# A change to a kernel

A Trainium2 kernel in Tile. Each change is traced through the code before it is run; then its result is given, and at the end why.

## The inputs

From the reference program:

~~~python
D_MODEL = 1024
BATCH = 1
SEQ = 512
DEPTH = 1
PLE_DIM = 256
NORM_EPS = 1e-6
DA_HEADS = 4
DA_HEAD_DIM = 64
DA_V_DIM = 2 * DA_HEAD_DIM
DA_QK = DA_HEADS * 2 * DA_HEAD_DIM
DA_WIDTH = DA_HEADS * DA_V_DIM
DA_IN_WIDTH = 2 * DA_QK + DA_WIDTH
ROPE_THETA = 500000.0
ROT_DIM = DA_HEAD_DIM // 4
Q_BLOCK = 128
RW_HEAD = 64
RW_WIDTH = D_MODEL - DA_WIDTH
RW_HEADS = RW_WIDTH // RW_HEAD
DECAY_LORA = 64
AAA_LORA = 64
GATE_LORA = 128
RW_IN_WIDTH = 3 * RW_WIDTH + DECAY_LORA + AAA_LORA + GATE_LORA
RW_GN_EPS = 64e-5
IN_WIDTH = DA_IN_WIDTH + RW_IN_WIDTH
PEER_HEADS = 8
N_KEYS = 128
N_EXPERTS = N_KEYS * N_KEYS
PEER_TOPK = 16
PEER_QDIM = 256
PEER_HALF = PEER_QDIM // 2
TOKEN_BLOCK = 128
kernel_name = "hymba_diffattn_rwkv7_peer_block"
~~~

The reference program's inputs, by name, type and shape:

~~~text
x: float32 [1, 512, 1024]
p: float32 [1, 1, 512, 256]
positions: int32 [1, 512]
norm_mix_g: float32 [1, 1024]
w_in: float32 [1, 1024, 3328]
lam_q1: float32 [1, 64]
lam_k1: float32 [1, 64]
lam_q2: float32 [1, 64]
lam_k2: float32 [1, 64]
da_subln_g: float32 [1, 128]
rw_mu: float32 [1, 1792]
rw_w0: float32 [1, 512]
rw_w_up: float32 [1, 64, 512]
rw_a0: float32 [1, 512]
rw_a_up: float32 [1, 64, 512]
rw_g_up: float32 [1, 128, 512]
rw_k_k: float32 [1, 512]
rw_k_a: float32 [1, 512]
rw_r_k: float32 [1, 8, 64]
rw_ln_g: float32 [1, 512]
rw_ln_b: float32 [1, 512]
w_out: float32 [1, 1024, 1024]
norm_ffn_g: float32 [1, 1024]
peer_w_q: float32 [1, 1024, 2048]
peer_sub_keys: float32 [1, 8, 2, 128, 128]
peer_u: float32 [1, 16384, 1024]
peer_v: float32 [1, 16384, 1024]
norm_ple_g: float32 [1, 1024]
ple_gate_w: float32 [1, 1024, 1024]
ple_proj_w: float32 [1, 256, 1024]
norm_final_g: float32 [1024]
~~~

## The kernel

This version passes the check below. Parts that the changes do not touch are left out, as marked.

~~~python
import math
from contextlib import ExitStack
import numpy as np
import concourse.bass as bass
import concourse.tile as tile
from concourse import mybir
F32 = mybir.dt.float32
F32R = mybir.dt.float32r
F16 = mybir.dt.float16
I32 = mybir.dt.int32
U32 = mybir.dt.uint32
AF = mybir.ActivationFunctionType
OP = mybir.AluOpType
AX = mybir.AxisListType
PSUM = bass.MemoryType.PSUM
T = 512
D = 1024
NB = 4
KC = 8
RW0 = 1536
LORA0 = 3072
NEG = -3.0e38
MASK = -2.0 ** 127
EPS = 1e-6
LAM_INIT = 0.8 - 0.6 * math.exp(-0.3 * 0)
EXPH = math.exp(-0.5)
NKEY = 128
WEAVE = (0, (1, 1, 1, 1, 1, 1, 0, 0), (1, 1, 1, 1, 1, 1, 0, 0), (1, 1, 1, 1, 1, 1, 0, 0), (1, 1, 1, 1, 1, 1, 0, 0))
PACE = (0,0,2,2)
SUMJ = 3
MARK = "r"
DAP = 4
STEPS = 4
DA0 = (1, (0,))
PLE0 = (0, 1, 2, 3, 4, 5, 6, 7)
PLE1 = (1, (0,))
DA1 = (3, (0, 1))
def bcast_row(ap, n):
    return bass.AP(tensor=ap.tensor, offset=ap.offset, ap=[[0, 128], [1, n]])
def by_row(ap):
    return bass.AP(tensor=ap.tensor, offset=ap.offset, ap=[[512, 4], [2048, 32], [1, 512]])
class Kernel:
    def __init__(self, tc, a, dbg=None):
        self.tc, self.nc, self.a = tc, tc.nc, a
        self.dbg = dbg or {}
        self.flip = 0
    def debug(self, name, src, dst=None):
        if name in self.dbg:
            self.nc.sync.dma_start(self.a[name] if dst is None else dst, src)
    def setup(self, base, wp):
        nc = self.nc
        self.wp = wp
        self.ident = base.tile([128, 128], F32, name="ident")
        nc.gpsimd.memset(self.ident, 1.0)
        nc.gpsimd.affine_select(self.ident, self.ident, pattern=[[1, 128]], base=0, channel_multiplier=-1,
                                compare_op=OP.is_equal, fill=0.0)
        self.eps = base.tile([128, 1], F32, name="eps")
        nc.vector.memset(self.eps, EPS)
    def pool(self, ctx, name, bufs=1, **kw):
        if kw.get("space") != bass.MemoryType.DRAM:
            kw["reuse_waits"] = "tile"
        return ctx.enter_context(self.tc.tile_pool(name=name, bufs=bufs, **kw))
    def load_bcast(self, pool, name, n, **kw):
        t = pool.tile([128, n], F32, name="b_" + name, **kw)
        self.nc.sync.dma_start(t, bcast_row(self.a[name], n))
        return t
    def rsqrt(self, pool, x, cols, name):
        nc = self.nc
        half = pool.tile([128, cols], F32, name=name + "h")
        nc.vector.tensor_scalar(half, x, -0.5, None, op0=OP.mult)
        bits = pool.tile([128, cols], I32, name=name + "i")
        nc.vector.tensor_scalar(bits, x.bitcast(I32), 1, None, op0=OP.logical_shift_right)
        guess = pool.tile([128, cols], I32, name=name)
        nc.vector.tensor_scalar(guess, bits, -1.0, float(0x5F3759DF), op0=OP.mult, op1=OP.add)
        y, t = guess.bitcast(F32), bits.bitcast(F32)
        for _ in range(3):
            nc.vector.tensor_tensor(t, y, half, op=OP.mult)
            nc.vector.tensor_tensor(t, t, y, op=OP.mult)
            nc.vector.scalar_tensor_tensor(y, t, 1.5, y, op0=OP.add, op1=OP.mult)
        return y
    def rstd(self, pool, ss, n, eps, cols=1, name="rs"):
        r = pool.tile([128, cols], F32, name=name + "m")
        self.nc.vector.tensor_scalar(r, ss, 1.0 / n, eps, op0=OP.mult, op1=OP.add)
        return self.rsqrt(pool, r, cols, name)
    def behind(self, i, first):
        self.tc.add_manual_dep(i.ins, first.ins.name, mybir.DependencyInfo(
            mybir.DependencyClass.NoSync, mybir.DependencyReason.DATA), reason="order")
    def squares(self, scr, h, ss):
        self.behind(self.nc.scalar.activation(scr, h, AF.Square, accum_out=ss), self.last_hi)
    def rms(self, r, ss):
        nc = self.nc
        nc.scalar.activation(r, ss, AF.Sqrt, bias=self.eps, scale=1.0 / D)
        nc.vector.reciprocal(r, r)
    def split_later(self, hi, lo, src, eng=None, g=None):
        nc = self.nc
        eng = eng or nc.vector
        if g is not None and eng is nc.gpsimd:
            eng.tensor_scalar(src, src, g, None, op0=OP.mult)
            g = None
        self.last_hi = nc.scalar.activation(hi, src, AF.Copy, **({} if g is None else {"scale": g}))
        def rest():
            if g is None:
                self.last_lo = eng.tensor_tensor(lo, src, hi.bitcast(F32), op=OP.subtract)
            else:
                self.last_lo = eng.scalar_tensor_tensor(lo, src, g, hi.bitcast(F32), op0=OP.mult, op1=OP.subtract)
        return rest
    def split(self, *args, **kw):
        self.split_later(*args, **kw)()
    def transpose_split(self, psum, xn, hi, lo, t0=0, k_to=0, tag="tp"):
        nc = self.nc
        nk = xn.shape[1] // 128
        for k0 in range(0, nk, 4):
            kn = min(4, nk - k0)
            ps = psum.tile([128, 4, 128], F32, name="tps", tag=tag)
            for k in range(kn):
                nc.tensor.transpose(ps[:, k, :], xn[:, (k0 + k) * 128:(k0 + k + 1) * 128], self.ident)
            d = slice(k_to + k0, k_to + k0 + kn)
            self.split(hi[:, d, t0:t0 + 128], lo[:, d, t0:t0 + 128], ps[:, :kn, :])
    def fetch(self, src, pattern=None):
        raw = self.wp.tile([128, D], F32, name="wraw", tag="raw", bufs=3)
        n = 1
        for x in src.shape[1:]:
            n *= x
        self.nc.sync.dma_start(raw[:, :n] if len(src.shape) == 2 else
                               raw[:, :n].rearrange("p (k n) -> p k n", k=src.shape[1]), src)
        return raw[:, :n]
    def halves_of(self, n):
        whi = self.wp.tile([128, D], F32R, name="whi", tag="hi", bufs=2)
        wlo = self.wp.tile([128, D], F32R, name="wlo", tag="lo", bufs=2)
        return whi[:, :n], wlo[:, :n]
    def halves(self, raw, eng=None):
        whi, wlo = self.halves_of(raw.shape[1])
        self.split(whi, wlo, raw, eng)
        return whi, wlo
    def stream(self, w, c0, n, nk=KC, eng=None, g=None):
        for k in range(0, nk, 2):
            raw = self.fetch(w[k * 128:(k + 2) * 128, c0:c0 + n].rearrange("(k p) n -> p k n", k=2))
            if g is None:
                hi, lo = self.halves(raw, eng)
            else:
                hi, lo = self.halves_of(raw.shape[1])
            for j in range(2):
                s = slice(j * n, (j + 1) * n)
                if g is not None:
                    self.split(hi[:, s], lo[:, s], raw[:, s], eng, g[:, k + j:k + j + 1])
                yield k + j, hi[:, s], lo[:, s]
    def proj(self, *args, **kw):
        for _ in self.proj_steps(*args, **kw):
            pass
    def proj_steps(self, psum, hi, lo, w, c0, n, consume, nk=KC, eng=None, g=None, among={}):
        nc = self.nc
        accs = [psum.tile([128, 512], F32, name=f"acc{b}", tag="acc", bufs=4) for b in range(NB)]
        for k, whi, wlo in self.stream(w, c0, n, nk, eng, g):
            for step in among.get(k, ()):
                step()
            for b in range(NB):
                s = slice(b * 128, b * 128 + 128)
                o = accs[b][:, :n]
# ... lines 159 to 166 left out
    def resident(self, pool, w, ks, eng=None, g=None):
        out = []
        for k in ks:
            raw = self.fetch(w[k * 128:(k + 1) * 128, :])
            if k < 2:
                hi, lo = self.halves_of(raw.shape[1])
            else:
                hi = pool.tile([128, D], F32R, name=f"rhi{k}")
                lo = pool.tile([128, D], F32R, name=f"rlo{k}")
            self.split(hi, lo, raw, eng[k % len(eng)] if eng else None, None if g is None else g[:, k:k + 1])
            out.append((hi, lo))
        return out
    def proj_block(self, psum, hi, lo, w, consume, bufs=4):
        for e in range(2):
            self.proj_parts(psum, [(hi, lo, e)], w, [lambda ps: consume(e, ps)], bufs)
    def proj_parts(self, psum, parts, w, consumers, bufs=4):
        nc = self.nc
        outs = [psum.tile([128, 512], F32, name="accr", tag="acc", bufs=bufs) for _ in parts]
        for k, (whi, wlo) in enumerate(w):
            for o, (hi, lo, e) in zip(outs, parts):
                d = slice(512 * e, 512 * e + 512)
                hk, lk = (x[k // 4][:, k % 4] if isinstance(x, list) else x[:, k] for x in (hi, lo))
                nc.tensor.matmul(o, hk, whi[:, d], start=(k == 0), stop=False)
                nc.tensor.matmul(o, hk, wlo[:, d], start=False, stop=False)
                nc.tensor.matmul(o, lk, whi[:, d], start=False, stop=(k == len(w) - 1))
        for o, consume in zip(outs, consumers):
            consume(o)
    def mixer_consts(self, pool):
# ... lines 195 to 210 left out
        self.tri_le = pool.tile([128, 128], F32, name="tri_le")
        nc.gpsimd.memset(self.tri_le, -EXPH)
        same_chunk(self.tri_le, 0)
        self.tri_lt = pool.tile([128, 128], F32, name="tri_lt")
        nc.gpsimd.memset(self.tri_lt, -EXPH)
        same_chunk(self.tri_lt, 1)
        self.tri_gt = pool.tile([128, 128], F32, name="tri_gt")
        nc.gpsimd.memset(self.tri_gt, -EXPH)
        same_chunk(self.tri_gt, 2)
        full = self.p2("mask", [128, 2, 128])
        nc.gpsimd.memset(full, 1.0)
        same_chunk(full[:, 0, :], 1)
        same_chunk(full[:, 1, :], 0)
        self.mask2 = pool.tile([128, 2, 32], F32, name="mask2")
        for c in range(4):
            q = slice(32 * c, 32 * c + 32)
            nc.gpsimd.tensor_copy(self.mask2[q], full[q, :, q])
        self.chunk_ind = pool.tile([128, 4], F32, name="chunk_ind")
        nc.gpsimd.memset(self.chunk_ind, -EXPH)
        nc.gpsimd.affine_select(self.chunk_ind, self.chunk_ind, pattern=[[-32, 4]], base=0, channel_multiplier=1,
                                compare_op=OP.is_ge, fill=0.0)
        nc.gpsimd.affine_select(self.chunk_ind, self.chunk_ind, pattern=[[32, 4]], base=31, channel_multiplier=-1,
                                compare_op=OP.is_ge, fill=0.0)
        causal = self.p2("causal", [128, 128])
        nc.gpsimd.memset(causal, 0.0)
        nc.gpsimd.affine_select(causal, causal, pattern=[[-1, 128]], base=0, channel_multiplier=1,
                                compare_op=OP.is_ge, fill=MASK)
        self.causal, self.ident_r = (pool.tile([128, 2, 128], F32R, name=x) for x in ("causal_r", "ident_r"))
        for dst, src in ((self.causal, causal), (self.ident_r, self.ident)):
            both = self.p2("both", [128, 2, 128])
            for i in range(4):
                q, r = slice(64 * (i // 2), 64 * (i // 2) + 64), slice(64 * (i % 2), 64 * (i % 2) + 64)
                nc.sync.dma_start(both[q, i % 2, :], src[r, :])
            nc.gpsimd.tensor_copy(dst, both)
        self.w_up = pool.tile([65, 512], F32, name="w_up")
        nc.sync.dma_start(self.w_up[0:64, :], a["rw_w_up"])
        nc.sync.dma_start(self.w_up[64:65, :], a["rw_w0"])
        self.a_up = pool.tile([65, 512], F32, name="a_up")
        nc.sync.dma_start(self.a_up[0:64, :], a["rw_a_up"])
        nc.sync.dma_start(self.a_up[64:65, :], a["rw_a0"])
        self.k_k = self.load_bcast(pool, "rw_k_k", 512)
        self.k_a = self.load_bcast(pool, "rw_k_a", 512)
        self.r_k = self.load_bcast(pool, "rw_r_k", 512)
    def late_consts(self, pool):
        nc, a = self.nc, self.a
        self.g_up = pool.tile([128, 512], F32, name="g_up")
        nc.sync.dma_start(self.g_up, a["rw_g_up"])
        self.ln_g = self.load_bcast(pool, "rw_ln_g", 512)
        self.ln_b = self.load_bcast(pool, "rw_ln_b", 512)
        self.subln = self.load_bcast(pool, "da_subln_g", 128)
        nc.vector.tensor_scalar(self.subln, self.subln, 1.0 - LAM_INIT, None, op0=OP.mult)
    def lambdas(self, pool):
        nc, a = self.nc, self.a
        lam = pool.tile([128, 4, 64], F32, name="lam")
        for i, nme in enumerate(("lam_q1", "lam_k1", "lam_q2", "lam_k2")):
            nc.sync.dma_start(lam[:, i, :], bcast_row(a[nme], 64))
        e = pool.tile([128, 2], F32, name="lame")
        scr = pool.tile([128, 64], F32, name="lams")
        for i in range(2):
            nc.vector.scalar_tensor_tensor(scr, lam[:, 2 * i, :], 1.0, lam[:, 2 * i + 1, :], op0=OP.mult, op1=OP.mult,
                                           accum_out=e[:, i:i + 1])
        self.behind(nc.scalar.activation(e, e, AF.Exp), self.last_z)
        self.nlam = pool.tile([128, 1], F32, name="nlam")
        nc.vector.tensor_sub(self.nlam, e[:, 1:2], e[:, 0:1])
        nc.vector.tensor_scalar(self.nlam, self.nlam, -LAM_INIT, None, op0=OP.add)
    def rope_tables(self, pool, tmp):
        nc, a = self.nc, self.a
        n = NB * 8
        pi32 = tmp.tile([128, NB], I32, name="pi32")
        nc.sync.dma_start(pi32, a["positions"])
        pf = tmp.tile([128, NB], F32, name="posf")
        nc.vector.tensor_copy(pf, pi32)
        freq = tmp.tile([128, 8], F32, name="freq")
        inv = np.power(np.float32(500000.0), -np.arange(8, dtype=np.float32) * np.float32(2.0) / np.float32(16))
        for j in range(8):
            nc.vector.memset(freq[:, j:j + 1], float(inv[j]))
        ang = tmp.tile([128, NB, 8], F32, name="ang")
        nc.vector.tensor_tensor(ang, pf[:, :, None].to_broadcast([128, NB, 8]),
                                freq[:, None, :].to_broadcast([128, NB, 8]), op=OP.mult)
        x = ang.rearrange("p b j -> p (b j)")
        def f(name):
            return tmp.tile([128, n], F32, name=name)
        def parts(v, bits, k=3):
            out, rest = [], v
            for i in range(k - 1):
                m, ex = math.frexp(rest)
                q = math.ldexp(round(math.ldexp(m, bits)), ex - bits)
                out.append(q)
                rest -= q
            out.append(float(np.float32(rest)))
            return out
        MAGIC = 1.5 * 2.0 ** 23
        P = parts(2 * math.pi, 10, 4)
        def reduce(y, name):
            q = f(name + "q")
            nc.vector.tensor_scalar(q, y, 1.0 / (2 * math.pi), MAGIC, op0=OP.mult, op1=OP.add)
            nc.vector.tensor_scalar(q, q, MAGIC, None, op0=OP.subtract)
            for c in P:
                nc.vector.scalar_tensor_tensor(y, q, -c, y, op0=OP.mult, op1=OP.add)
        def high(y, step, name):
            h = f(name)
            m = MAGIC * step
            nc.vector.tensor_scalar(h, y, m, None, op0=OP.add)
            nc.vector.tensor_scalar(h, h, m, None, op0=OP.subtract)
            nc.vector.tensor_sub(y, y, h)
            return h
        x0 = f("x0")
        nc.vector.tensor_copy(x0, x)
        terms = []
        for step, nme in ((2.0 ** 20, "h2"), (2.0 ** 9, "h1")):
            h = high(x0, step, nme)
            c = parts(math.remainder(step, 2 * math.pi), 12)
            y = f(nme + "y")
            nc.vector.tensor_scalar(y, h, c[0] / step, None, op0=OP.mult)
            reduce(y, nme)
            for cc in c[1:]:
                nc.vector.scalar_tensor_tensor(y, h, cc / step, y, op0=OP.mult, op1=OP.add)
            terms.append(y)
        reduce(x0, "x0")
        for y in terms:
            nc.vector.tensor_add(x0, x0, y)
        reduce(x0, "xr")
        self.sin = pool.tile([128, NB, 8], F32, name="sin")
        self.cos = pool.tile([128, NB, 8], F32, name="cos")
        lim = 3.1415925
        nc.vector.tensor_scalar(x0, x0, lim, -lim, op0=OP.min, op1=OP.max)
        self.behind(nc.scalar.activation(self.sin.rearrange("p b j -> p (b j)"), x0, AF.Sin), self.last_z)
        w = f("xw")
        nc.vector.tensor_scalar(x0, x0, math.pi / 2, None, op0=OP.add)
        nc.vector.tensor_scalar(w, x0, math.pi, -2 * math.pi, op0=OP.is_gt, op1=OP.mult)
        nc.vector.tensor_add(x0, x0, w)
        nc.vector.tensor_scalar(x0, x0, lim, -lim, op0=OP.min, op1=OP.max)
        nc.scalar.activation(self.cos.rearrange("p b j -> p (b j)"), x0, AF.Sin)
    def p2(self, name, shape=(128, 512), dt=F32):
        return self.pages.tile(list(shape), dt, name=name, tag="p2", bufs=32)
    def p4(self, name, shape=(128, 1024), dt=F32):
        return self.pages.tile(list(shape), dt, name=name, tag="p4", bufs=12)
    def shift_group(self, rs, alloc, g0, n):
        nc = self.nc
        zs = {}
        zt = {}
        mu = self.p2("mu")
        nc.sync.dma_start(mu[:, :n], bcast_row(self.a["rw_mu"][:, g0:g0 + n], n))
        def consume(b, ps):
            zt[b] = self.p2("z")
            self.last_z = nc.scalar.activation(zt[b][:, :n], ps, AF.Copy, scale=rs[:, b:b + 1])
            if b == NB - 1:
                for x in range(NB):
                    shift(x)
        def shift(b):
            z, zp = zt[b], self.p2("zp")
            nc.sync.dma_start(zp[1:113, :n], z[0:112, :n])
            nc.sync.dma_start(zp[113:128, :n], z[112:127, :n])
            if b == 0:
                nc.vector.memset(zp[0:1, :n], 0.0)
            else:
                nc.sync.dma_start(zp[0:1, :n], zt[b - 1][127:128, :n])
            nc.gpsimd.tensor_tensor(zp[:, :n], zp[:, :n], z[:, :n], op=OP.subtract)
            nc.gpsimd.tensor_tensor(zp[:, :n], zp[:, :n], mu[:, :n], op=OP.mult)
            o = alloc()
            nc.gpsimd.tensor_tensor(o, z[:, :n], zp[:, :n], op=OP.add)
            zs[b] = o
        return zs, consume
    def rw_keys(self, ks):
        nc, sm, p2 = self.nc, self.small, self.p2
        nr = sm.tile([128, NB * 8], F32, name="knr", bufs=1)
        kks = []
        for b in range(NB):
            kk = p2("kk")
            self.behind(nc.vector.tensor_mul(kk, ks[b], self.k_k), self.last_lo)
            sq = p2("ksq")
            self.behind(nc.scalar.activation(sq, kk, AF.Square), self.last_hi)
            nc.vector.tensor_reduce(nr[:, b * 8:b * 8 + 8], sq.rearrange("p (h i) -> p h i", h=8), axis=AX.X, op=OP.add)
            kks.append(kk)
        nr = self.rsqrt(sm, nr, NB * 8, "knx")
        nc.vector.tensor_scalar(nr, nr, 1e12, None, op0=OP.min)
        for b, kk in enumerate(kks):
            kk3 = kk.rearrange("p (h i) -> p h i", h=8)
            nc.vector.tensor_tensor(kk3, kk3, nr[:, b * 8:b * 8 + 8, None].to_broadcast([128, 8, 64]), op=OP.mult)
        return kks
    def rw_prepare(self, b, psum, r, k, v, kk, lx, st):
        nc = self.nc
        ident, sm, p2, p4 = self.ident, self.small, self.p2, self.p4
        st["v"] = v
        nc.sync.dma_start(by_row(self.d_v[b]), v)
        self.behind(nc.scalar.activation(lx[:, 0:64], lx[:, 0:64], AF.Tanh), self.mark)
        self.behind(nc.scalar.activation(lx[:, 128:256], lx[:, 128:256], AF.Sigmoid), self.mark)
        pt = psum.tile([128, 3, 128], F32, name="ptl", tag="tp")
        nc.tensor.transpose(pt[0:64, 0, :], lx[:, 0:64], ident)
        nc.tensor.transpose(pt[0:64, 1, :], lx[:, 64:128], ident)
        nc.tensor.transpose(pt[:, 2, :], lx[:, 128:256], ident)
        lw = sm.tile([65, 2, 128], F32, name="lw")
        nc.vector.memset(lw[64:65, :, :], 1.0)
        nc.vector.tensor_copy(lw[0:64, :, :], pt[0:64, 0:2, :])
        st["lg"] = sm.tile([128, 128], F32, name="lg", bufs=NB)
        self.anchor = nc.vector.tensor_copy(st["lg"], pt[:, 2, :])
        p1 = psum.tile([128, 512], F32, name="plw", tag="mm")
        nc.tensor.matmul(p1, lw[:, 0, :], self.w_up, start=True, stop=True)
        sw = p2("sw")
        nc.scalar.activation(sw, p1, AF.Sigmoid)
        pa = psum.tile([128, 512], F32, name="pla", tag="mm")
        nc.tensor.matmul(pa, lw[:, 1, :], self.a_up, start=True, stop=True)
        aa = p2("aa")
        nc.scalar.activation(aa, pa, AF.Sigmoid)
        pc = psum.tile([128, 512], F32, name="pcum", tag="mm")
        nc.tensor.matmul(pc, self.tri_le, sw, start=True, stop=True)
        e_in, e_inv, e_ex, e_end = p2("e_in"), p2("e_inv"), p2("e_ex"), p2("e_end")
        nc.scalar.activation(e_in, pc, AF.Exp)
        nc.scalar.activation(e_inv, pc, AF.Exp, scale=-1.0)
        px = psum.tile([128, 512], F32, name="pex", tag="mm")
        nc.tensor.matmul(px, self.tri_lt, sw, start=True, stop=True)
        nc.scalar.activation(e_ex, px, AF.Exp)
        pr = psum.tile([128, 512], F32, name="prem", tag="mm")
        nc.tensor.matmul(pr, self.tri_gt, sw, start=True, stop=True)
        nc.scalar.activation(e_end, pr, AF.Exp)
        pp = psum.tile([128, 4, 4], F32, name="ppc", tag="tp")
        for m in range(4):
            nc.tensor.matmul(pp[:, m, :], sw[:, m * 128:(m + 1) * 128], self.chunk_ind, start=True, stop=True)
        st["pc"] = sm.tile([128, 4, 4], F32, name="pcc", bufs=NB)
        nc.scalar.activation(st["pc"], pp, AF.Exp)
        yield
        ka = p2("ka")
        nc.vector.scalar_tensor_tensor(ka, aa, 1.0, self.k_a, op0=OP.subtract, op1=OP.mult)
        k2 = k
        nc.vector.scalar_tensor_tensor(k2, ka, 1.0, k, op0=OP.add, op1=OP.mult)
        al, rt = e_ex, e_in
        nc.vector.scalar_tensor_tensor(al, kk, -1.0, e_ex, op0=OP.mult, op1=OP.mult)
        nc.sync.dma_start(self.d_xg[b][:, 0:512], al)
        nc.vector.tensor_mul(rt, r, e_in)
        self.anchor = nc.vector.tensor_mul(aa, aa, kk)
        yield
        be, kt = p2("be"), p2("kt")
        nc.vector.tensor_mul(be, aa, e_inv)
        nc.vector.tensor_mul(kt, k2, e_inv)
        bon = e_inv
        nc.vector.tensor_mul(bon, r, k2)
        nc.vector.tensor_mul(bon, bon, self.r_k)
        st["bonus"] = sm.tile([128, 8], F32, name="bonus", bufs=NB)
        bh, kh = aa, k2
        nc.vector.tensor_mul(bh, aa, e_end)
        self.anchor = nc.vector.tensor_mul(kh, k2, e_end)
        nc.sync.dma_start(by_row(self.d_bh[b]), bh)
        nc.sync.dma_start(by_row(self.d_kh[b]), kh)
        yield
        nc.vector.tensor_reduce(st["bonus"], bon.rearrange("p (h i) -> p h i", h=8), axis=AX.X, op=OP.add)
        art = p4("art", [128, 4, 2, 128])
        bet, ktt = p2("beT"), p2("ktT")
        st["rtT"] = p2("rtT", [128, 4, 128])
        for src, dst in ((be, bet), (al, art[:, :, 0, :]), (rt, art[:, :, 1, :]), (kt, ktt)):
            pt = psum.tile([128, 4, 128], F32, name="ptr", tag="tp")
            for m in range(4):
                nc.tensor.transpose(pt[:, m, :], src[:, m * 128:(m + 1) * 128], ident)
            if dst is bet or dst is ktt:
                nc.scalar.activation(dst, pt.rearrange("p m t -> p (m t)"), AF.Copy)
            else:
                nc.scalar.activation(dst, pt, AF.Copy)
                if src is rt:
                    self.anchor = nc.vector.tensor_copy(st["rtT"], pt)
        yield
        st["ab"] = self.diagonal(psum, bet, art, "ab")
        yield
        for c in range(4):
            ad = self.ad[b // 2]
            dst = bass.AP(tensor=ad.tensor, offset=ad.offset + (b % 2 * 32 + c * 8) * 1024,
                          ap=[[32, 32], [1024, 8], [1, 32]])
            nc.sync.dma_start(dst, st["ab"][32 * c:32 * c + 32, :, 0, :])
        ak = self.diagonal(psum, ktt, art, "ak")
        yield
        for x, dram in ((0, self.d_xg[b][:, 512:1024]), (1, self.d_yk[b])):
            pg = psum.tile([128, 8, 64], F32, name="pg", tag="mm")
# ... lines 481 to 488 left out
    def corners(self):
        return [(i % 2, (i // 2 + 2 * (i % 2)) % 4) for i in range(8)]
    def diagonal(self, psum, lhs, art, name):
        nc = self.nc
        ps = [psum.tile([128, 4, 2, 32], F32, name="psA", tag="mm") for s in range(2)]
# ... lines 494 to 503 left out
    def rw_solve(self, half):
        nc = self.nc
        u = self.p4("sol_u", [128, 32, 32])
        x, pr = (self.p2(y, [128, 16, 32]) for y in ("sol_x", "sol_p"))
        uf, xf = (y.rearrange("p s t -> p (s t)") for y in (u, x))
# ... lines 509 to 524 left out
    def rw_solved(self, b, st, post, psum):
# ... lines 526 to 528 left out
        for c in range(4):
            src = bass.AP(tensor=td.tensor, offset=td.offset + (b % 2 * 32 + c * 8) * 1024,
                          ap=[[32, 32], [1024, 8], [1, 32]])
            nc.sync.dma_start(tt[32 * c:32 * c + 32], src)
        xg = self.p4("xg", [128, 2, 512])
        nc.sync.dma_start(xg.rearrange("p x c -> p (x c)"), self.d_xg[b])
        st["bh"], st["yk"] = self.p2("bhr"), self.p2("ykr")
        nc.sync.dma_start(st["bh"], by_row(self.d_bh[b]))
        st["bk"], st["uv"] = self.p4("bk", [128, 4, 4, 64]), self.p4("uv", [128, 4, 4, 64])
        for par in range(2):
            o = 64 * par
# ... lines 540 to 544 left out
        wu = post.tile([128, 2, 8, 64], F32, name="wu", bufs=2)
        for q in range(2):
            ps = psum.tile([128, 4, 2, 64], F32, name="pwu", tag="mm")
# ... lines 548 to 554 left out
        for c in range(4):
            for par in range(2):
                nc.sync.dma_start(st["uv"][64 * par:64 * par + 32, c], wu[32 * c:32 * c + 32, 1, par::2, :])
        mt = self.p4("mt", [128, 4, 4, 64])
        for c in range(4):
            q = slice(32 * c, 32 * c + 32)
            pm = psum.tile([128, 4, 96], F32, name="pmt", tag="mm")
# ... lines 562 to 572 left out
    def rw_states(self, b, st, s_in, psum):
# ... lines 574 to 576 left out
        for c in range(4):
# ... lines 578 to 580 left out
            ps = psum.tile([128, 4, 64], F32, name="pst", tag="tp")
# ... lines 582 to 599 left out
    def rw_out(self, b, st, psum, out):
        nc = self.nc
        sm = self.small
        p3 = psum.tile([128, 512], F32, name="plg", tag="mm")
# ... lines 604 to 613 left out
        py = [psum.tile([128, 4, 64], F32, name="py", tag="mm") for par in range(2)]
# ... lines 615 to 629 left out
        mean = sm.tile([128, 8], F32, name="mean")
# ... lines 631 to 635 left out
        var = sm.tile([128, 8], F32, name="var")
# ... lines 637 to 656 left out
    def da_turn(self, b, z, zT, psum):
        nc = self.nc
        pt = psum.tile([128, 4, 128], F32, name="ptq", tag="tp")
        for h in range(4):
            nc.tensor.transpose(pt[:, h, :], z[:, b % 2, h * 128:(h + 1) * 128], self.ident)
        hi, lo = zT
        if isinstance(hi, list):
            for i in range(2):
                d = slice(b * 128, b * 128 + 128)
                self.split(hi[i][:, :, d], lo[i][:, :, d], pt[:, 2 * i:2 * i + 2, :])
        else:
            self.split(hi, lo, pt, g=0.125)
    def da_block(self, b, qT, kT, vs, psum, out):
# ... lines 670 to 673 left out
        st = sm.tile([128, 4, 4], F32, name="sm")
        for h in range(4):
            pq = self.p4("pexp", [128, 2, 512])
            p = [pq[:, 0], pq[:, 1]]
            ps = [psum.tile([128, 512], F32, name="psS", tag="acc", bufs=4) for c in range(2)]
# ... lines 679 to 693 left out
            f = sm.tile([128, 1], F32, name="smf")
# ... lines 695 to 697 left out
            pt = psum.tile([128, 4, 128], F32, name="pta", tag="tp")
            for kb in range(b + 1):
                nc.tensor.transpose(pt[:, kb, :], p[0][:, kb * 128:kb * 128 + 128], self.ident)
            if h % 2 == 0:
                ah2 = self.p4("ah", [128, 2, 4, 128])
            ah = ah2[:, h % 2]
            nc.scalar.activation(ah[:, :b + 1, :], pt[:, :b + 1, :], AF.Copy)
            av.append(ah)
            yield
        po = psum.tile([128, 4, 128], F32, name="po", tag="acc", bufs=4)
        ss = sm.tile([128, 4], F32, name="oss")
        r0 = sm.tile([128, 4], F32, name="osr")
# ... lines 710 to 724 left out
    def ple_proj(self, psum):
        a = self.a
        w = [self.halves(self.fetch(a["ple_proj_w"][k * 128:(k + 1) * 128, :]), self.nc.gpsimd) for k in range(2)]
        hi, lo = (self.p4(f"p{x}", [128, 2, T], F32R) for x in ("hi", "lo"))
        raw = self.fetch(a["pT"].rearrange("(k p) t -> p k t", k=2))
        self.split(*(x.rearrange("p k t -> p (k t)") for x in (hi, lo)), raw, self.nc.gpsimd)
# ... lines 731 to 734 left out
                def eat(ps):
                    o = self.p2("pp")
                    self.nc.scalar.activation(o, ps, AF.Copy)
                    self.nc.sync.dma_start(self.pd[b][:, 512 * e:512 * e + 512], o)
                self.proj_parts(psum, [(hi[:, :, s], lo[:, :, s], e)], w, [eat])
                yield
    def mixers(self, ocat_pool, psum):
        tc, nc, a = self.tc, self.nc, self.a
        w = a["w_in"]
        with ExitStack() as ctx:
            dram = self.pool(ctx, "mx_dram", space=bass.MemoryType.DRAM)
            self.ad = [dram.tile([64, 1024], F32, name=f"ad{i}") for i in range(2)]
            self.td = [dram.tile([64, 1024], F32, name=f"td{i}") for i in range(2)]
            self.d_xg = [dram.tile([128, 1024], F32, name=f"d_xg{b}") for b in range(NB)]
            self.d_bh, self.d_kh, self.d_v, self.d_yk = ([dram.tile([128, 512], F32, name=f"d_{x}{b}") for b in range(NB)]
# ... lines 750 to 754 left out
            hi = act.tile([128, KC, T], F32R, name="uhi")
            lo = act.tile([128, KC, T], F32R, name="ulo")
            g = cpool.tile([128, KC], F32, name="g_mix")
            nc.sync.dma_start(g, a["norm_mix_gT"])
            rs = cpool.tile([128, NB], F32, name="r_mix")
            self.pages = self.pool(ctx, "mx_pages")
            ssx = cpool.tile([128, NB], F32, name="ss_mix")
            def columns(k):
                xt = self.p4("xt", [128, 2, T])
                nc.sync.dma_start(xt, a["xT"][k * 128:(k + 2) * 128, :].rearrange("(k p) t -> p k t", k=2))
                self.split(hi[:, k:k + 2], lo[:, k:k + 2], xt)
            def square(b):
                x = self.p4("xb")
                nc.sync.dma_start(x, a["x"][b * 128:b * 128 + 128, :])
                self.squares(x, x, ssx[:, b:b + 1])
            def row_scales():
                self.rms(rs, ssx)
            p2, p4 = self.p2, self.p4
            zs = {}
            columns(0)
# ... lines 775 to 777 left out
            for tag, c0, n in (("k", 512, 512), ("l", 1536, 256), ("r", 0, 512), ("v", 1024, 512)):
                z, consume = self.shift_group(rs, (lambda: self.small.tile([128, 256], F32, name="zsl", bufs=NB))
# ... lines 780 to 786 left out
            self.lambdas(cpool)
            zd, qT, kT, vs = {}, {}, [[p4(f"kT{x}{i}", [128, 2, T], F32R) for i in range(2)]
                                  for x in ("hi", "lo")], {}
            def eat_z(b, ps):
                if b % 2 == 0:
                    zd[b // 2] = p4("zqk", [128, 2, 512])
                nc.scalar.activation(zd[b // 2][:, b % 2], ps, AF.Copy, scale=rs[:, b:b + 1])
            def eat_v(b, ps):
                vs[b] = p2("dav")
                nc.scalar.activation(vs[b], ps, AF.Copy, scale=rs[:, b:b + 1])
            sts = [{} for b in range(NB)]
            solve = self.rw_solve(0)
            def projections():
                for i, eat in enumerate((eat_z, eat_z, eat_v)):
                    yield from self.proj_steps(psum, hi, lo, w, 512 * i, 512, eat, g=g)
                    if i < 2:
                        for x in range(2):
                            self.da_rope(zd[x], 2 * x)
                    for b in range(NB) if i < 2 else ():
                        if i == 0:
                            qT[b] = [p2(f"qT{x}", [128, 4, 128], F32R) for x in ("hi", "lo")]
                        self.da_turn(b, zd[b // 2], kT if i else qT[b], psum)
                        if b % DAP == DAP - 1:
                            yield
# ... lines 811 to 813 left out
            for b in range(NB):
                for i, _ in enumerate(self.rw_prepare(b, psum, zs["r"][b], zs["k"][b], zs["v"][b],
                                                      kk[b], zs["l"][b], sts[b])):
                    for _ in range(PACE[b]):
                        next(solve, None)
                    for _ in range(WEAVE[1 + b][i % len(WEAVE[1 + b])]):
# ... lines 820 to 823 left out
            ocat = [ocat_pool.tile([128, D], F32, name=f"ocat{b}") for b in range(NB)]
            ocat_pool.first = [ocat_pool.tile([128, KC, 128], F32R, name=f"o{x}0") for x in ("hi", "lo")]
            post = self.pool(ctx, "mx_post", side="right")
            self.late_consts(cpool)
            def rw():
                s = None
                for b in range(NB):
                    self.rw_solved(b, sts[b], post, psum)
                    yield
                    yield from self.rw_states(b, sts[b], s, psum)
                    s = sts[b]["after"]
                    self.rw_out(b, sts[b], psum, ocat[b][:, 512:1024])
                    yield
            def da():
                for b in range(NB):
                    yield from self.da_block(b, qT[b], kT, vs, psum, ocat[b][:, 0:512])
# ... lines 840 to 859 left out
    def out_proj(self, ocat, first, h, ss, psum):
        nc, a = self.nc, self.a
        with ExitStack() as ctx:
# ... lines 863 to 867 left out
            for b in range(NB):
                T_of[b] = first if b == 0 else [act.tile([128, KC, 128], F32R, name=f"o{x}{b}") for x in ("hi", "lo")]
# ... lines 870 to 873 left out
                def eat(b, e, ps):
                    d = slice(512 * e, 512 * e + 512)
                    nc.vector.tensor_tensor(h[b][:, d], ps, h[b][:, d], op=OP.add)
                    scr = act.tile([128, 512], F32, name="sqo", bufs=2)
                    nc.scalar.activation(scr, h[b][:, d], AF.Square, accum_out=ss[:, b, e:e + 1])
# ... lines 879 to 883 left out
    def top16(self, tmp, src, n, vals, idx):
        nc = self.nc
        nc.vector.max(vals[:, 0:8], src)
        nc.vector.max_index(idx[:, 0:8], vals[:, 0:8], src)
        rest = tmp.tile([128, n], F32, name=f"rest{n}", bufs=2)
        nc.vector.match_replace(rest, vals[:, 0:8], src, NEG)
        nc.vector.max(vals[:, 8:16], rest)
        nc.vector.max_index(idx[:, 8:16], vals[:, 8:16], rest)
    def retrieve(self, hi, lo, pool):
        tc, nc, a = self.tc, self.nc, self.a
        self.sels = []
        ids = [pool.tile([128, 8, 16], F32, name=f"ids{b}") for b in range(NB)]
        best = [pool.tile([128, 8, 16], F32, name=f"best{b}") for b in range(NB)]
# ... lines 897 to 900 left out
        with ExitStack() as ctx:
# ... lines 902 to 904 left out
            keys = qp.tile([128, 16, 128], F32, name="keys", bufs=1)
            nc.sync.dma_start(keys, a["sub_keys"])
            num = qp.tile([128, n], F16, name="num", bufs=1)
            nc.gpsimd.iota(num, pattern=[[1, n]], base=0, channel_multiplier=0,
                           allow_small_or_imprecise_dtypes=True)
            with ExitStack() as c2:
                psum = self.pool(c2, "q_psum", 4, space=PSUM)
                for cg in range(4):
                    accs = [psum.tile([128, 512], F32, name=f"accq{j}", tag="acc") for j in range(4)]
# ... lines 914 to 919 left out
                    qT = qp.tile([128, 4, T], F32, name="qTp")
                    for j in range(4):
                        nc.scalar.activation(qT[:, j, :], accs[j], AF.Copy)
                    for b in range(NB):
                        ps = sc.tile([128, 4, 128], F32, name="psc")
# ... lines 925 to 929 left out
            for b in (1, 2, 3, 0):
                g = best[b]
                mx = tmp.tile([128, 8], F32, name="gmx")
# ... lines 933 to 935 left out
                sm = tmp.tile([128, 8], F32, name="gsm")
# ... lines 937 to 940 left out
    def pick(self, b, cg, ps, tmp, num, n, runs, ids, best):
        nc = self.nc
        sv = tmp.tile([128, 2, 2, 16], F32, name="sv")
        si = tmp.tile([128, 2, 2, 16], U32, name="si")
# ... lines 945 to 948 left out
        sf = tmp.tile([128, 2, 2, 16], F32, name="sf")
        nc.vector.tensor_copy(sf, si)
        row = tmp.tile([128, 2, 16], F32, name="srow")
        nc.scalar.activation(row, sf[:, :, 0, :], AF.Copy, scale=float(NKEY))
        cand = tmp.tile([128, 2, n], F32, name="cand")
        cid = tmp.tile([128, 2, n], F32, name="cid")
        for i, ni, nj, at in runs:
            shape = [128, 2, ni, nj]
            nc.vector.tensor_tensor(cand[:, :, at:at + ni * nj].rearrange("p h (i j) -> p h i j", j=nj),
                                    sv[:, :, 0, i:i + ni, None].to_broadcast(shape),
                                    sv[:, :, 1, None, 0:nj].to_broadcast(shape), op=OP.add)
            for h in range(2):
                if nj == 1:
# ... lines 962 to 967 left out
        pos = tmp.tile([128, 2, 16], U32, name="pos")
        for j in range(2):
            self.top16(tmp, cand[:, j, :], n, best[b][:, 2 * cg + j, :], pos[:, j, :])
        p16 = tmp.tile([128, 2, 16, 2], F16, name="p16")
        nc.vector.tensor_copy(p16, pos[:, :, :, None].to_broadcast([128, 2, 16, 2]))
        oh = tmp.tile([128, 2, 16, n], F16, name="oh1")
# ... lines 974 to 977 left out
        for j in range(2):
            sel = tmp.tile([128, 16, n], F32, name="sel")
            nc.gpsimd.tensor_tensor(sel, oh[:, j], cid[:, j, None, :].to_broadcast([128, 16, n]), op=OP.mult)
            self.sels.append((ids[b][:, 2 * cg + j, :], sel))
    def sum_up(self):
        for x, sel in self.sels:
            self.nc.vector.tensor_reduce(x, sel, axis=AX.X, op=OP.add)
        self.sels = []
    def peer(self, outer, acc0, hdram, rp, hi, lo, xn0, u2, close):
        tc, nc, a = self.tc, self.nc, self.a
        NT = T - 128
        GS = 2.0 ** 14
        GRP, TB, AHEAD, ROWS = 64, 8, 42, 4
        PRE = 18
        PR = 4
        PT = PR * NT // GRP
        PAGE = PR * NT
        NQ = NT // TB
        flat = "p h k -> p (h k)"
        with ExitStack() as ctx:
# ... lines 998 to 1001 left out
            ahead = [dram.tile([128, NT], F32, name=f"ahead{n}") for n in range(AHEAD)]
            def fetch(tick):
                kind, c = tick
                src = a["ple_gate_w"][c * 128:(c + 1) * 128, :] if kind == "T" else a["peer_uT"][c].rearrange("p k j -> p (k j)") if kind == "H" else \
                    a["peer_v"][c * 128:c * 128 + 128, :]
                weights[tick] = self.fetch(src)
            def halves(tick, eng=nc.vector):
                kind, c = tick
                raw = weights[tick]
                weights[tick] = self.halves_of(raw.shape[1])
                if kind == "T":
                    return self.split_later(*weights[tick], raw, nc.vector, g_ple[:, c:c + 1])
                return self.split_later(*weights[tick], raw, eng)
            def hidden(c, psum, among=()):
                whi, wlo = weights.pop(("H", c))
                ps = psum.tile([128, NT], F32, name="phid", tag="hid")
# ... lines 1018 to 1024 left out
                if c < AHEAD:
                    g = rp.tile([128, D], F32, name="row", bufs=ROWS)[:, :NT]
                else:
                    g = cp.tile([128, NT], F32, name="gelu", bufs=3)
# ... lines 1029 to 1033 left out
            def recall(c):
                if c < AHEAD:
                    cs[c] = cp.tile([128, NT], F32, name="gelu", bufs=3)
                    nc.sync.dma_start(cs[c], ahead[c])
# ... lines 1038 to 1047 left out
            def run_ahead(upto, eng=nc.vector):
                for i in range(nahead[0], upto):
                    fetch(ticks[i + 3])
                    halves(ticks[i], eng)()
                    hidden(ticks[i][1], ps_h)
                nahead[0] = max(nahead[0], upto)
# ... lines 1054 to 1059 left out
            gates = self.pool(ctx, "pe_gates").tile([128, PAGE + GRP * NT], F32, name="gates")
# ... lines 1061 to 1063 left out
            ij = cst.tile([128, 2, NT, 2], F16, name="ij")
            ghi = cst.tile([128, NT, 2], F16, name="ghi")
            glo = cst.tile([128, NT, 2], F16, name="glo")
            iot = cst.tile([128, 128], F16, name="iot")
            nc.gpsimd.iota(iot, pattern=[[1, 128]], base=0, channel_multiplier=0,
                           allow_small_or_imprecise_dtypes=True)
            idx = cst.tile([128, 128], I32, name="idx")
            hid0 = ids[1].rearrange(flat)
            g_ple = outer_small.tile([128, KC], F32, name="g_ple")
            nc.sync.dma_start(g_ple, a["norm_ple_gT"])
            for b in range(1, NB):
                s = slice((b - 1) * 128, b * 128)
                pt = ps_a.tile([128, 2, 128], F32, name="ptg", tag="g")
                for i, src in enumerate((ids[b], gate[b])):
                    nc.tensor.transpose(pt[:, i, :], src.rearrange(flat), self.ident)
                it = rp.tile([128, D], F32, name="row", bufs=ROWS)[:, :NT].bitcast(I32)
# ... lines 1080 to 1089 left out
            def gate_hot(grp, q):
                jj = gp.tile([128, TB, 128], F16, name="jj", tag="jj")
                gi = gp.tile([128, 2, TB, GRP], F16, name="gi", tag="gi")
                i0 = grp * GRP
                s = slice(q * TB, q * TB + TB)
                def spread(v, n):
                    return v[:, s, None, :].to_broadcast([128, TB, n // 2, 2])
                def pairs(x):
                    return x.rearrange("p t (n d) -> p t n d", d=2)
                def count(c0, n):
                    return iot[:, c0:c0 + n].rearrange("p (n d) -> p n d", d=2)[:, None].to_broadcast([128, TB, n // 2, 2])
# ... lines 1101 to 1106 left out
            def gate_dense(grp, at, jj, gi, psum):
                ps = psum.tile([128, TB, GRP], F32, name="pg", tag="g")
                for t in range(TB):
                    for i in range(2):
                        nc.tensor.matmul(ps[:, t], jj[:, t], gi[:, i, t], start=i == 0, stop=i == 1)
                o = second[:, :, at // PT, at % PT:at % PT + TB] if grp else first[:, :, at:at + TB]
                nc.scalar.activation(o, ps.rearrange("p t i -> p i t"), AF.Copy)
            def weigh(c):
                g = cs.pop(c)
                if c < GRP:
                    nc.vector.tensor_tensor(g, g, first[:, c], op=OP.mult)
                else:
                    gm = g.rearrange("p (m t) -> p m t", t=PT)
                    nc.vector.tensor_tensor(gm, gm, second[:, c - GRP], op=OP.mult)
                cs[c] = g
            def weighed(c):
                g = cs[c]
                chi = cp.tile([128, NT], F32R, name="chi")
                clo = cp.tile([128, NT], F32R, name="clo")
                self.split(chi, clo, g, g=1.0 / GS)
                cs[c] = chi, clo
            def combine(c, psum, among=()):
                vhi, vlo = weights.pop(("V", c))
                chi, clo = cs.pop(c)
                for b in range(NB - 1):
                    s = slice(b * 128, b * 128 + 128)
                    if c == 0:
                        for e in range(2):
                            outs[b, e] = psum.tile([128, 512], F32, name=f"po{b}{e}", tag=f"po{b}{e}")
# ... lines 1136 to 1150 left out
            def issue(upto):
                while state["issued"] < min(upto, len(queue)):
                    kind, k = queue[state["issued"]]
                    state["issued"] += 1
                    if kind == "G":
                        continue
                    row = rp.tile([128, D], F32, name="row", bufs=ROWS)
                    nc.gpsimd.indirect_dma_start(out=row, out_offset=None, in_=a["peer_u" if kind == "U" else "peer_v"],
                                                 in_offset=bass.IndirectOffsetOnAxis(ap=idx[:, k:k + 1], axis=0))
                    rows[kind, k] = row
# ... lines 1161 to 1186 left out
            with tc.manual_schedule():
                hot, res, first_T = [], [], []
                def first_half(e, tag):
                    hilo = [gp.tile([128, 4, 128], F32R, name=f"t{x}0", tag=x) for x in ("jj", "gi")]
                    self.transpose_split(ph, acc0[:, 512 * e:512 * e + 512], *hilo, tag=tag)
                    first_T.append(hilo)
# ... lines 1193 to 1197 left out
                for i in range(AHEAD, len(ticks)):
                    kind, n = ticks[i]
                    fetch((ticks + [("T", k) for k in range(3)])[i + 3])
                    if i + 3 >= len(ticks):
                        r = rp.tile([128, D], F32, name="row", bufs=ROWS)
# ... lines 1203 to 1213 left out
                    else:
# ... lines 1215 to 1232 left out
                        if n < AHEAD - 1 and n % 2 and n > 1:
                            use()
        return ph, [acc0] + res, outs, [list(x) for x in zip(*first_T)], g_ple, [weights["T", k] for k in range(3)]
    def tail(self, psum, h, outs, first, g, begun):
        tc, nc, a = self.tc, self.nc, self.a
        with ExitStack() as ctx:
# ... lines 1239 to 1245 left out
            for k in range(3, KC):
                raws[k] = act.tile([128, D], F32, name=f"graw{k}")
                nc.sync.dma_start(raws[k], gate[k * 128:(k + 1) * 128, :])
            gf = self.load_bcast(act, "norm_final_g", D)
            pp = [act.tile([128, D], F32, name=f"pp{b}") for b in range(NB)]
            for b in range(NB):
                nc.sync.dma_start(pp[b], self.pd[b])
            rs = act.tile([128, NB], F32, name="r_ple")
            hs = [first] + [[act.tile([128, KC, 128], F32R, name=f"t{x}{b}") for x in ("hi", "lo")]
                            for b in range(1, NB)]
            ss = [act.tile([128, 4], F32, name=f"ssf{b}") for b in range(NB)]
            accs = {}
            banks = iter([f"po{b}{e}" for b in (0, 1, 2, 0, 1) for e in range(2)])
            def weight(k, eng=None):
                w[k] = [act.tile([128, D], F32R, name=f"g{x}{k}") for x in ("hi", "lo")]
                self.split(*w[k], raws[k], eng, g=g[:, k:k + 1])
            def add(b):
                for e in range(2):
                    d = slice(512 * e, 512 * e + 512)
                    nc.vector.tensor_tensor(h[b][:, d], outs[b - 1, e], h[b][:, d], op=OP.add)
            def squares(b):
                ssb = tmp.tile([128, 1], F32, name="ss")
                nc.scalar.activation(tmp.tile([128, D], F32, name="sqs", bufs=1), h[b], AF.Square, accum_out=ssb)
                self.rms(rs[:, b:b + 1], ssb)
            def part(b, c0, n, ks, order):
                for k in ks:
                    if k == order[0]:
                        accs[b, c0] = psum.tile([128, 512], F32, name="accr", tag=next(banks))[:, :n]
                    o, d = accs[b, c0], slice(c0, c0 + n)
                    hk, lk = (x[k // 4][:, k % 4] if isinstance(x, list) else x[:, k] for x in hs[b])
                    nc.tensor.matmul(o, hk, w[k][0][:, d], start=(k == order[0]), stop=False)
                    nc.tensor.matmul(o, hk, w[k][1][:, d], start=False, stop=False)
                    nc.tensor.matmul(o, lk, w[k][0][:, d], start=False, stop=(k == order[-1]))
            def eat(b, c0, n, i):
                d = slice(c0, c0 + n)
                sg = tmp.tile([128, 512], F32, name="psg")[:, :n]
                last = nc.scalar.activation(sg, accs.pop((b, c0)), AF.Sigmoid, scale=rs[:, b:b + 1])
                if (b, c0 + n) == (NB - 1, D):
                    self.behind(nc.scalar.activation(tmp.tile([128, 1], F32, name="early"), self.eps, AF.Sqrt), last)
                nc.vector.tensor_mul(sg, sg, pp[b][:, d])
                nc.vector.tensor_add(h[b][:, d], h[b][:, d], sg)
                nc.scalar.activation(sg, h[b][:, d], AF.Square, accum_out=ss[b][:, i:i + 1])
            def finish(b, n):
                r = tmp.tile([128, 1], F32, name="ssr")
                nc.vector.tensor_reduce(r, ss[b][:, :n], axis=AX.X, op=OP.add)
                if b == NB - 1:
                    self.rms(r, r)
                else:
                    r = self.rstd(tmp, r, D, EPS, name="fin")
                for e in range(2):
                    d = slice(512 * e, 512 * e + 512)
                    o = tmp.tile([128, 512], F32, name="fout")
                    nc.vector.scalar_tensor_tensor(o, h[b][:, d], r, gf[:, d], op0=OP.mult, op1=OP.mult)
                    nc.sync.dma_start(a["out"][b * 128:b * 128 + 128, d], o)
            def turn(b):
                for e, tag in enumerate(("hid", "g")):
                    self.transpose_split(psum, h[b][:, 512 * e:512 * e + 512], *hs[b], k_to=4 * e, tag=tag)
# ... lines 1303 to 1333 left out
    def build(self):
        nc, a = self.nc, self.a
        with ExitStack() as ctx:
# ... lines 1337 to 1339 left out
            self.pd = [dram.tile([128, D], F32, name=f"pd{b}") for b in range(NB)]
            octx = ExitStack()
            class Late:
                pool = None
                def tile(s, *args, **kw):
                    s.pool = s.pool or self.pool(octx, "ocat", side="right")
                    return s.pool.tile(*args, **kw)
# ... lines 1347 to 1351 left out
            h = [hp.tile([128, D], F32, name="h0")]
            ss = hp.tile([128, NB, 2], F32, name="ss_ffn")
            hctx = ExitStack()
            hx = self.pool(hctx, "hx")
            h += [hx.tile([128, D], F32, name=f"h{b}") for b in range(1, NB)]
# ... lines 1357 to 1362 left out
            hd = [dram.tile([128, D], F32, name=f"hd{b}") for b in range(1, NB)]
            with ExitStack() as c2:
                sp = self.pool(c2, "ffn", side="right")
                dhi = sp.tile([128, KC, T - 128], F32R, name="u2dhi")
                dlo = sp.tile([128, KC, T - 128], F32R, name="u2dlo")
                xn0 = sp.tile([128, D], F32, name="xn0")
                qctx = ExitStack()
                qp = self.pool(qctx, "u2", side="right")
                hi = qp.tile([128, KC, T], F32R, name="u2hi")
                lo = qp.tile([128, KC, T], F32R, name="u2lo")
                with ExitStack() as c3:
                    psum = self.pool(c3, "n2_ps", 2, space=PSUM)
                    for b in range(NB):
                        r = inp.tile([128, 1], F32, name="r")
                        nc.vector.tensor_add(r, ss[:, b, 0:1], ss[:, b, 1:2])
                        self.rms(r, r)
                        xn = xn0 if b == 0 else inp.tile([128, D], F32, name="xn")
# ... lines 1380 to 1392 left out
    def arr(n):
        return np.ascontiguousarray(np.asarray(inputs[n]))
    def c(x):
        return np.ascontiguousarray(x)
# ... lines 1397 to 1423 left out
def kernel(**inputs):
# ... lines 1425 to 1429 left out
    for n, v in laid.items():
        arrays[f"in_{n}_dram"] = v
        aps[n] = nc.dram_tensor(f"in_{n}_dram", v.shape, mybir.dt.from_np(v.dtype), kind="ExternalInput").ap()
    aps["out"] = nc.dram_tensor("out_0_dram", (T, D), F32, kind="ExternalOutput").ap()
# ... lines 1434 to 1438 left out
~~~

## The check

Each version is built for the chip and then run in the instruction-level simulator with its race detector on. The run must end, and the outputs must be finite and agree with the reference within bounds. A version can fail by a data race, a semaphore race, a deadlock, NaN or inf, wrong values, a read of memory that it has not written, or a refusal by the build. The simulator fills memory that was never written with NaN and refuses most reads of bytes that still belong to an earlier tile. Tile gives a tile its slot at its first write; tiles of one tag take their slots in the order in which the code first writes them, while other ready work may be reordered; a deadlock over slots is found when the kernel is built.

## Change 1, to the kernel above

~~~diff
--- before.py
+++ after.py
@@ -342,9 +342,9 @@
         nc.vector.tensor_scalar(x0, x0, lim, -lim, op0=OP.min, op1=OP.max)
         nc.scalar.activation(self.cos.rearrange("p b j -> p (b j)"), x0, AF.Sin)
     def p2(self, name, shape=(128, 512), dt=F32):
-        return self.pages.tile(list(shape), dt, name=name, tag="p2", bufs=32)
+        return self.pages.tile(list(shape), dt, name=name, tag="p2", bufs=28)
     def p4(self, name, shape=(128, 1024), dt=F32):
-        return self.pages.tile(list(shape), dt, name=name, tag="p4", bufs=12)
+        return self.pages.tile(list(shape), dt, name=name, tag="p4", bufs=14)
     def shift_group(self, rs, alloc, g0, n):
         nc = self.nc
         zs = {}
~~~

### Trace

1. There is one hunk with two lines.
   - `p2` keeps its tag, shape and dtype, and goes from `bufs=32` to `bufs=28`.
   - `p4` keeps its tag and goes from `bufs=12` to `bufs=14`.
   - Both tags are in `self.pages`, in SBUF. No PSUM bank, explicit semaphore or index is touched.

2. Does the space still fit? A `p2` slot is 512 × 4 = 2048 bytes per partition, and a `p4` slot is 1024 × 4 = 4096. Before: 32 × 2048 + 12 × 4096 = 114688. After: 28 × 2048 + 14 × 4096 = 57344 + 57344 = 114688. The total is identical, so the pool cannot newly run out of space.

3. Can `p4` suffer? Two more slots only let a first write happen earlier. Releases and semaphores are still generated from accesses, so reuse remains ordered. This half closes.

4. Does fewer `p2` slots create a race or stale read? A tile waits for the release of its slot's last owner, which depends on all accessors. The only possible harm is a wait that never ends, so live tiles must be counted.

5. First trips, in `shift_group`: `mu`, four `z`, then `zp` and `o` per block. Groups k, r and v use `p2` outputs if their hidden allocator matches; l uses `small`. At the last group, k and r hold 8, `kk` holds 4, `mu` 1, `z` 4, `zp` up to 4 and outputs 4, giving 25. That is under 28, and `zp` frees as it goes.

6. What enters `rw_prepare`? `zs["r"]`, `zs["k"]`, `zs["v"]` and `kk`: 16 tiles. Per finished block, `r`, `k` and `kk` free up. `st["v"] = v` retains v, `st["rtT"] = p2(...)` adds one, and `st["ab"]` is kept in `st`. Its indexing `[32 * c:32 * c + 32, :, 0, :]` with eight heads and two 32-wide parts is 512 columns, one `p2` page; its allocation line in `diagonal` is left out.

7. What do the woven projections add? `qT[b] = [p2(f"qT{x}", ...)...]` makes 8 tiles over four blocks, held until `da_block`. `vs[b] = p2("dav")` makes 4 more, also held until then. `WEAVE` advances one step for each of the first six yields of a block. The yield spacing inside `proj_steps` is left out.

8. Middle trip, b = 2, assuming q has been turned by then. Retained: r, k, kk for blocks 2 and 3 (6), v (4), `rtT` for 0 and 1 (2), `ab` for 0 and 1 (2), `qT` (8). That is 22 without any `dav`. The block then writes `sw`, `aa`, `e_in`, `e_inv`, `e_ex`, `e_end`: 28. `sw` can free after the `pp` matmuls, leaving 27.

9. Next in code order, `PACE[2]` is 2, so `next(solve, None)` runs after the first yield and before `ka`. `rw_solve` names `sol_x` and `sol_p`, both `p2`. If both are first written there, 27 + 2 = 29 precede `ka`, the thirtieth. With 32 slots this fits; with 28 the second solver page has no slot.

10. Could something free one? `aa` is read by `ka`, then by `aa * kk`. `kk` frees only after that product, `r` only after `bon`, which reads `k2`, which needs `ka`. `e_ex` and `e_in` are overwritten in place as `al` and `rt` and stay live until transposed. `qT` needs the later `da_block`; v and `rtT` need later output and state work. Reordering ready work does not help, because `ka` stands behind the solver pages in the tag's order. The cycle is closed unless a hidden line drops a tile earlier.

11. Last trip, b = 3: retained 3 + 4 + 3 + 3 + 8 = 21; with five block pages after `sw`, plus `ka`, 27. If the solver has finished, this fits; any `dav` already written pushes it past 28. Is 32 consistent with this? Yes: the counts reach 30 or 31, so the passing constant holds.

12. Later stage: v 4, `rtT` 4, `ab` 4, `qT` 8 and `dav` 4 make 24, and `bhr` with `ykr` makes 26. Two remain for the second solve, `pp` pages and any scratch in `rw_out`. This is also tight; the hidden scratch is not counted.

13. Weighing: space and ordering are unaffected. The one hazard is `p2` exhaustion, where the printed retained tiles plus the woven solver or `dav` pages exceed 28 but not 32, and the releases lie behind the blocked first write. The weave spacing and `diagonal`'s allocation are unseen, so a fit remains possible. The forecast is a deadlock over slots found when the kernel is built.

Verdict before the run: it deadlocks (chance of passing: 33 in 100).

### Result

The version deadlocked.

~~~text
DeadlockException: Deadlock detected!
Tile acc0_2218 (needed by I-2228, InstMatmult from kernel.py::159) is waiting for a slot of tag 'acc' of pool 'mx_psum' (bufs=4); all of that tag's slots are held by acc0_1555, acc1_1556, acc2_1557, acc3_1558.
Tile sol_p_1802 (needed by I-1809, InstTensorTensor from kernel.py::517) is waiting for a slot of tag 'p2' of pool 'mx_pages' (bufs=28); all of that tag's slots are held by aa_1777, ab_1230, ab_1611, e_end_1784, e_ex_1783, e_in_1781, e_inv_1782, kk_745, kk_750, qThi_1489, qThi_1498, qThi_1507, qThi_1516, qTlo_1490, qTlo_1499, qTlo_1508, qTlo_1517, rtT_1156, rtT_1529, sol_x_1801, zs_376, zs_384, zs_724, zs_732, zs_923, zs_931, zs_939, zs_947.
Tile whi_2389 (needed by I-2391, InstActivation from kernel.py::100) is waiting for a slot of tag 'hi' of pool 'weights' (bufs=2); all of that tag's slots are held by whi_2224, whi_2282.
Tile wraw_2612 (needed by I-2613, InstDMACopy from kernel.py::124) is waiting for a slot of tag 'raw' of pool 'weights' (bufs=3); all of that tag's slots are held by wraw_2387, wraw_2544, wraw_2606.
If the tiles on a line above must be live at the same time, raise bufs= for their tag or give some of them another tag.
  line 1434, in kernel: with tile.TileContext(nc) as tc:
~~~

## Trying a fix

Step 9 found it: `sol_p_1802` is the 29th page of `p2`, whose 28 slots include `sol_x_1801`; step 10's `ka` would be the 30th. The repair needs two fewer pages: both solver pages fill one 4096-byte `p4` page, which the change's added slots supply.

~~~diff
--- before.py
+++ after.py
@@ -505,5 +505,6 @@
         nc = self.nc
         u = self.p4("sol_u", [128, 32, 32])
-        x, pr = (self.p2(y, [128, 16, 32]) for y in ("sol_x", "sol_p"))
+        xp = self.p4("sol_xp", [128, 2, 16, 32])
+        x, pr = xp[:, 0], xp[:, 1]
         uf, xf = (y.rearrange("p s t -> p (s t)") for y in (u, x))
         nc.gpsimd.memset(x, 0.0)
~~~

At block 2, 22 retained pages, five block pages and `ka` make 28; after `ka` and that block's `kk` free, `be` and `kt` make 28 again. Space is unchanged. `p4` passed with 12 slots, and one joint page per solver fits in 14. The risk is the late stage, where hidden scratch joins `bhr`, `ykr` and the retained pages. A pass is more likely than not. Chance of passing: 64 in 100.

The patched version passed the check.

The run confirms that 28 `p2` and 14 `p4` slots suffice once the solver pages share one `p4` page; the patched version was not run on a chip. The patch cures the fault and keeps both lines of the change. It gives up a `p4` slot while a solver page is live and, by the printed count, leaves no spare `p2` slot in block 2. The late stage, where the forecast guessed at left-out scratch, fits as well.

## Why change 1 failed

The rule comes from the check's description: tiles of one tag are first written in code order, so `ka` cannot pass a blocked solver page. Slots return only when their owners are released. Here those releases lie behind `sol_p` or `ka`, or in the later `da_block`, output and state work. Before the change, 32 slots held the 30 pages that are live at `ka`, which protected these lines. The waits on `acc`, `hi` and `raw` are likely queued behind that cycle.

On a chip. The build stops while the instructions are being ordered, so no program exists and nothing reaches a chip.

The trace in hindsight. The forecast was right. Steps 8 to 10 decided it, and they hold.

Step 11 is false in "any `dav` already written pushes it past 28": one `dav` makes 27 + 1 = 28, which fits; two make 29.

Steps 6 to 9 and 12 rested on left-out lines. The message settles that `ab` is a `p2` page, that all eight `qT` pages were held, that no `dav` was held, and that `sol_x` had its slot while `sol_p` waited. The tightness that step 12 feared is not fatal: the patched version passed with 28 slots, its solver pages being in `p4`.

To carry over. When a change takes slots from a tag, count that tag's live tiles at each first write, those of woven generators included. Where the count exceeds the slots, check whether every release that could free one lies behind the blocked first write; if so, the build deadlocks.
